# A change to a kernel

A Trainium2 kernel in Tile. Each change is traced through the code before it is run; then its result is given, and at the end why.

## The inputs

From the reference program:

~~~python
D_MODEL = 1024
BATCH = 1
SEQ = 256
DEPTH = 2
N_A_LAYERS = DEPTH // 2
N_B_LAYERS = DEPTH - N_A_LAYERS
PLE_DIM = 256
DN_ALPHA = (2.0 * DEPTH) ** 0.25
DN_BETA = (8.0 * DEPTH) ** -0.25
NORM_EPS = 1e-5
ML_HEADS = 8
ML_QK_DIM = D_MODEL // (2 * ML_HEADS)
ML_V_DIM = D_MODEL // ML_HEADS
ML_CHUNK = 64
ML_Q_END = ML_HEADS * ML_QK_DIM
ML_K_END = 2 * ML_HEADS * ML_QK_DIM
ML_V_END = ML_K_END + ML_HEADS * ML_V_DIM
ML_I_END = ML_V_END + ML_HEADS
ML_F_END = ML_I_END + ML_HEADS
ML_IN_COLS = ML_F_END + D_MODEL
MLA_HEADS = 8
MLA_NOPE_DIM = 128
MLA_ROPE_DIM = 64
MLA_V_DIM = 128
MLA_KV_RANK = 256
MLA_Q_RANK = 384
ROPE_THETA = 10000.0
ATTN_BLOCK = 128
PEER_HEADS = 8
PEER_N_KEYS = 128
PEER_N_EXPERTS = PEER_N_KEYS * PEER_N_KEYS
PEER_KEY_DIM = 256
PEER_HALF = PEER_KEY_DIM // 2
PEER_TOPK = 16
PEER_BLOCK = 128
DEPTH_2 = 1
RET_HEADS = 4
RET_QK_DIM = 128
RET_V_DIM = 256
RET_CHUNK = 128
RET_QK_W = RET_HEADS * RET_QK_DIM
RET_V_W = RET_HEADS * RET_V_DIM
def setup_inputs(seed=0):
    out = dict(first_inputs(seed))
    for name, value in second_inputs(seed + 1).items():
        if name != "x":
            out[name + "_2"] = value
    return out
def setup_inputs(seed=0):
    import zlib
    import numpy as np
    out = dict(_drawn_inputs(seed))
    spreads = {}
    factors = {'kv_norm_g': 4.924, 'b_q_norm_g': 6.532, 'na_rel_bias_2': 8.0, 'ffn2_post_norm_2': 3.654}
    for name, (base, spread) in spreads.items():
        noise = np.random.default_rng([zlib.crc32(name.encode()), seed]).standard_normal(out[name].shape)
        drawn = base * np.exp(spread * noise) if base else spread * noise
        out[name] = __import__('jax').numpy.asarray(drawn.astype(out[name].dtype))
    for name, factor in factors.items():
        out[name] = (out[name] * factor).astype(out[name].dtype)
    return out
~~~

## The kernel

This version passes the check below. Parts that the changes do not touch are left out, as marked.

~~~python
import math
from contextlib import ExitStack
import numpy as np
import concourse.bass as bass
import concourse.tile as tile
from concourse import mybir
F32 = mybir.dt.float32
F32R = mybir.dt.float32r
F16 = mybir.dt.float16
I32 = mybir.dt.int32
U32 = mybir.dt.uint32
AF = mybir.ActivationFunctionType
ALU = mybir.AluOpType
AX = mybir.AxisListType.X
PSUM = bass.MemoryType.PSUM
P = 128
D = 1024
S = 256
NT = S // P
KC = D // P
# ... lines 21 to 50 left out
def units_mlstm(i):
# ... lines 52 to 59 left out
    return out + wo[KC - TAIL:] + n_units(i["ple_w_proj"][0])
# ... lines 61 to 66 left out
def units_peer(i, layer):
    out = t_units(i["peer_w_q"][layer])
    u = i["peer_u"][layer].reshape(P, P, KC, P).transpose(0, 3, 2, 1)
    out += [b.reshape(P, -1) for b in u]
    return out + n_units(i["peer_v"][layer]) + n_units(i["ple_w_gate"][layer])
def units_mla(i):
# ... lines 73 to 91 left out
    return out + of["wo"][KC - TAIL:] + n_units(i["ple_w_proj"][1])
# ... lines 93 to 164 left out
    at = np.where(inside, ri * 31 + ci, 15 * 31)
# ... lines 166 to 169 left out
class Stream:
    def __init__(self, k, pool, tag, size, widths, src, raw=3, parts=3):
        self.pool = pool
        self.k, self.tag, self.size, self.widths, self.src = k, tag, size, widths, src
# ... lines 174 to 195 left out
    def load(self, i):
        n, w = (i - self.borrow.start) % (self.raw + len(self.lent_raws)) - self.raw, self.widths[i]
        t = self.lent_raws[n] if i in self.borrow and n >= 0 else self.tile(i, "raw", F32, self.raw)
        self.k.tc.keep_in_program_order(self.k.nc.sync.dma_start(out=t[:, :w], in_=self.src[i, :, :w]))
# ... lines 200 to 224 left out
    def begin(self, i):
# ... lines 226 to 228 left out
        k.nc.gpsimd.dma_start(out=lo[:, :w], in_=self.src[i, :, :w], accum_op=ALU.add)
        self.begun[i] = lo
    def fill(self):
        while self.done < min(self.n, self.target()):
            ring = self.ring(self.done)
            if ring is None:
# ... lines 235 to 246 left out
    def next(self, hold=False):
        if not hold:
            self.oldest = self.i
        self.fill()
        self.i += 1
        return self.parts.pop(self.i - 1)
# ... lines 253 to 255 left out
class Keys(Stream):
    def __init__(self, k, pool, layer, room):
        super().__init__(k, pool, "k", P, [P] * 16, None)
        self.room = room
        for i in range(0, 16, 4):
            c = slice(16 * layer + i, 16 * layer + i + 4)
# ... lines 262 to 264 left out
class Net:
    def __init__(self, tc, ctx, ins, widths, out):
        self.tc, self.nc, self.a, self.out = tc, tc.nc, ins, out
        self.n = 0
        self.late = []
        self.gp = ctx.enter_context(tc.tile_pool(name="gp", bufs=1))
        self.dp = ctx.enter_context(tc.tile_pool(name="dp", bufs=1, space=bass.MemoryType.DRAM))
        self.pp = ctx.enter_context(tc.tile_pool(name="pp", bufs=1, space=PSUM))
        nc = self.nc
        self.w = Stream(self, ctx.enter_context(tc.tile_pool(name="wp", bufs=1)), "w", UNIT, sum(widths, []), ins["wst"])
        self.until = 0
        self.x = [self.gp.tile([P, D], F32, tag=f"x{i}", name=f"x{i}") for i in range(NT)]
        self.ident = self.gp.tile([P, P], F32, tag="ident", name="ident")
        self.mhalf = self.gp.tile([P, 16], F32, tag="mhalf", name="mhalf")
        nc.vector.memset(self.mhalf, -0.5)
        self.scratch = self.gp.tile([P, 1], F32, tag="scratch", name="scratch")
    def start(self, first, gain):
        nc = self.nc
        with self.tc.tile_pool(name="start", bufs=1) as pool:
            nc.scalar.copy(self.mhalf[:, :1], self.mhalf[:, 1:2])
            self.w.load_ahead()
            t = self.t(pool, [P, KC, S], "xTin")
            for k in range(0, KC, 2):
                nc.scalar.dma_start(out=t[:, k:k + 2], in_=self.a["xT"][:, k:k + 2])
            nc.scalar.dma_start(out=self.ident, in_=self.a["ident"])
            if gain is None:
                self.xT = self.new_xT()
                for k in range(0, KC, 2):
                    c = slice(k, k + 2)
                    (nc.scalar.copy if k else nc.vector.tensor_copy)(self.xT[0][:, c], t[:, c])
                    nc.vector.tensor_tensor(self.xT[1][:, c], t[:, c], self.xT[0][:, c].bitcast(F32), op=ALU.subtract)
                    self.w.fill()
            else:
                self.load_x()
                g = self.bcast(pool, gain, D, "preg")
                for ti in range(NT):
                    self.pre_rms(pool, ti, g)()
            if first != STAGES[0]:
                if gain is None:
                    self.load_x()
    def expect(self, func):
        self.tc.keep_in_program_order(self.nc.scalar.activation(self.scratch, self.mhalf[:, :1], func))
    def more(self, pool, tail=TAIL, until=None):
        new = lambda i, x: self.t(pool, [P, UNIT], f"more{x}", F32R, bufs=tail)
        self.w.extend(Ring(tail, new), until or self.until)
    def in_order(self):
        return self.tc.manual_schedule(engines={mybir.EngineType.DVE})
    def load_x(self):
        for i in range(NT):
            self.load(self.x[i], self.a["x"][i * P:(i + 1) * P, :], self.nc.sync)
    def nm(self, s):
        self.n += 1
        return f"{s}_{self.n}"
    def t(self, pool, shape, tag, dt=F32, bufs=1):
        return pool.tile(shape, dt, tag=tag, name=self.nm(tag), bufs=bufs)
    def ps(self):
        return self.pp.tile([P, 512], F32, tag="ps", name=self.nm("ps"), bufs=4)
    def ac(self):
        return self.pp.tile([P, 512], F32, tag="acc", name=self.nm("acc"), bufs=4)
    def acc(self):
        return [[self.ac() for _ in range(2)] for _ in range(NT)]
    def load(self, out, in_, queue=None):
        d = (queue or self.nc.gpsimd).dma_start(out=out, in_=in_)
        if queue is self.nc.sync:
            self.tc.keep_in_program_order(d)
    def const(self, name, shape, pool):
        t = pool.tile(shape, F32, tag="c_" + name, name=self.nm("c_" + name), bufs=1)
        self.load(t, self.a[name])
        return t
    def bcast(self, pool, ap, n, tag, queue=None):
        t = self.t(pool, [P, n], tag)
        self.load(t, bass.AP(tensor=ap.tensor, offset=ap.offset, ap=[[0, P], [1, n]]), queue)
        return t
    def split(self, src, hi, lo, pool=False):
        self.nc.scalar.copy(hi, src)
        (self.nc.gpsimd if pool else self.nc.vector).tensor_tensor(lo, src, hi.bitcast(F32), op=ALU.subtract)
    def mm(self, ps, a, b, start, stop):
        mm = self.nc.tensor.matmul
        mm(ps, a[0], b[0], start=start, stop=False)
        mm(ps, a[0], b[1], start=False, stop=False)
        mm(ps, a[1], b[0], start=False, stop=stop)
# ... lines 346 to 351 stand in the diff
        for g in range(0, n, 4):
            m = min(4, n - g)
            ps = self.ps()
            for j in range(m):
                nc.tensor.transpose(ps[:, j * P:(j + 1) * P], src[:, (g + j) * P:(g + j + 1) * P], self.ident)
            v = ps[:, :m * P].rearrange("p (c t) -> p c t", c=m)
            hi = xT[0][:, c0 + g:c0 + g + m, ti * P:(ti + 1) * P]
            lo = xT[1][:, c0 + g:c0 + g + m, ti * P:(ti + 1) * P]
            self.split(v, hi, lo)
    def rstd(self, pool, var, n, eps, more=None):
        t = self.t(pool, [P, n], "rstd", bufs=4)
        if more is None:
            self.nc.vector.tensor_scalar_add(t, var, float(eps))
        else:
            self.nc.vector.tensor_scalar(t, var, more, float(eps), op0=ALU.add, op1=ALU.add)
        self.nc.gpsimd.tensor_tensor(t, t, self.mhalf[:, :n], op=ALU.pow)
        return t
    def cols(self, ps, xT, unit, nk=KC):
        w = [u.rearrange("p (k c) -> p k c", k=nk) for u in unit]
        for k in range(nk):
            self.mm(ps[:, :S], (w[0][:, k], w[1][:, k]), (xT[0][:, k], xT[1][:, k]), k == 0, k == nk - 1)
    def cols_late(self, ps, xT, unit):
        mm = self.nc.tensor.matmul
        w = [u.rearrange("p (k c) -> p k c", k=KC) for u in unit]
# ... lines 376 to 381 stand in the diff
        if done:
            self.w.tail_at(self.w.i + nk)
        if before:
            self.rows_head(acc, xT)
        if then:
            then()
        for k in range(TAIL if before else 0, n):
            self.rows_k(acc, xT, k, self.w.next(), k == 0, k == nk - 1)
        if done:
            self.rows_tail(acc, [(xT, k) for k in range(n, nk)], n == 0, done)
        return acc
    def rows_tail(self, acc, parts, start, done):
        n = len(parts)
        ws = [self.w.next(hold=j > 0) for j in range(n)]
        for ti in range(NT):
            steps = done(ti, acc[ti])
            for h in range(2):
                for j, (xT, k) in enumerate(parts):
                    self.rows_k(acc, xT, k, ws[j], start and j == 0, j == n - 1, (ti,), (h,))
                next(steps)
            if ti:
                self.late.pop(0)()
            self.late.append(next(steps))
        for _ in range(n):
            self.w.release()
    def flush(self):
        while self.late:
            self.late.pop(0)()
    def rows_head(self, acc, xT):
        ws = [self.w.next(hold=k > 0) for k in range(TAIL)]
        for ti in range(NT):
            if ti:
                self.flush()
            for k in range(TAIL):
                self.rows_k(acc, xT, k, ws[k], k == 0, False, (ti,))
                if ti == NT - 1:
                    self.w.release()
    def rows_k(self, acc, xT, k, w, start, stop, tiles=range(NT), halves=range(2)):
        mm = self.nc.tensor.matmul
        for ti in tiles:
            hi, lo = (x[:, k, ti * P:(ti + 1) * P] for x in xT)
            for a, b, first, last in ((hi, 0, start, False), (hi, 1, False, False), (lo, 0, False, stop)):
                for h in halves:
                    mm(acc[ti][h], a, w[b][:, h * 512:(h + 1) * 512], start=first, stop=last)
    def halves(self, t):
        return [t[:, :512], t[:, 512:]]
    def to_xT(self, ti, src):
        if ti == 0:
            self.xT = self.new_xT()
        for h, s in enumerate(self.halves(src)):
            self.transpose_split(s, self.xT, ti, 4 * h, 4)
    def layer_norm(self, pool, gb):
        nc = self.nc
        g, b = (self.halves(t) for t in gb)
        def done(ti, acc):
            x = self.x[ti]
            st = self.t(pool, [P, 2, 6], "lnst", bufs=2)
            for h, xh in enumerate(self.halves(x)):
                nc.vector.scalar_tensor_tensor(xh, xh, ALPHA, acc[h], op0=ALU.mult, op1=ALU.add)
                nc.vector.bn_stats(st[:, h], xh)
                yield
            mv = self.t(pool, [P, 2], "lnmv", bufs=2)
            nc.vector.bn_aggr(mv, st.rearrange("p a b -> p (a b)"))
            r = self.rstd(pool, mv[:, 1:2], 1, LN_EPS)
            for h, xh in enumerate(self.halves(x)):
                nc.vector.scalar_tensor_tensor(xh, xh, mv[:, 0:1], g[h], op0=ALU.subtract, op1=ALU.mult)
            for h, xh in enumerate(self.halves(x)):
                nc.vector.scalar_tensor_tensor(xh, xh, r, b[h], op0=ALU.mult, op1=ALU.add)
            yield lambda: self.to_xT(ti, x)
        return done
    def pre_rms(self, pool, ti, g):
        nc = self.nc
        y = self.t(pool, [P, D], "rmsy", bufs=2)
# ... lines 455 to 461 left out
    def post_rms(self, pool, g, factor, pre):
        nc = self.nc
        def done(ti, acc):
# ... lines 465 to 474 left out
            for h, yh in enumerate(self.halves(y)):
                xh = self.halves(x)[h]
                nc.vector.scalar_tensor_tensor(xh, yh, r, xh, op0=ALU.mult, op1=ALU.add)
                if pre is None:
                    nc.sync.dma_start(out=self.out[ti * P:(ti + 1) * P, h * 512:(h + 1) * 512], in_=xh)
            yield self.pre_rms(pool, ti, pre) if pre is not None else (lambda: None)
        return done
    def log_sigmoid(self, pool, z, n):
# ... lines 483 to 493 left out
        for d in (13, 11, 9, 7, 5, 3):
            v.scalar_tensor_tensor(p, p, 1.0 / d, s, op0=ALU.add, op1=ALU.mult)
        v.scalar_tensor_tensor(q, p, 1.0, w, op0=ALU.add, op1=ALU.mult)
        v.tensor_scalar_min(o, z, 0.0)
        v.scalar_tensor_tensor(o, q, -2.0, o, op0=ALU.mult, op1=ALU.add)
        return o
    def mlstm(self, gain):
        nc, v, tc = self.nc, self.nc.vector, self.tc
        mm = nc.tensor.matmul
        with tc.tile_pool(name="ml", bufs=1) as pool, self.in_order():
# ... lines 504 to 506 left out
            def values(ks):
                for k in ks:
                    self.rows_k(acc, self.xT, k, self.w.next(), k == 0, k == KC - 1)
# ... lines 510 to 516 left out
            w = [u.rearrange("p (k c) -> p k c", k=KC) for u in self.w.next()]
            ps = self.ps()
            for k in range(KC):
                self.mm(ps[:16, :S], (w[0][:, k], w[1][:, k]), (self.xT[0][:, k], self.xT[1][:, k]), k == 0, k == KC - 1)
# ... lines 521 to 523 left out
            def rounded(src, shape, tag):
                t = self.t(pool, shape, tag, F32R)
                nc.scalar.copy(t, src)
# ... lines 527 to 540 left out
            values(range(ML_GATES + 1, KC - 1))
# ... lines 542 to 544 left out
            values(range(KC - 1, KC))
            qT = self.t(pool, [P, 2, 4, S], "qT", F32R)
            kT = self.t(pool, [P, 2, 4, S], "kT", F32R)
            def keep_values():
                for ti in range(NT):
                    for h in range(2):
                        c = slice(h * 512, (h + 1) * 512)
                        self.split(acc[ti][h], vh[:, 0, ti, c], vh[:, 1, ti, c])
            def pair(j, between=None):
                for dst, scale in ((qT, 1.0), (kT, 0.125)):
                    ps = self.ps()
                    self.cols(ps, self.xT, self.w.next())
# ... lines 557 to 559 left out
                    nc.scalar.mul(dst[:, 0, j], ps[:, :S], scale)
                    v.scalar_tensor_tensor(dst[:, 1, j], ps[:, :S], scale, dst[:, 0, j].bitcast(F32), op0=ALU.mult, op1=ALU.subtract)
            pair(0, keep_values)
            ps = self.ps()
            for n in range(NT + 1):
# ... lines 565 to 567 left out
                for j, (a, b) in enumerate(steps):
                    mm(ps[:, n * 8:(n + 1) * 8], a, b, start=j == 0, stop=j == len(steps) - 1)
# ... lines 570 to 572 left out
            spans = (slice(0, P), slice(P, P + S))
            at = self.t(pool, [H8, 384], "at")
            ps = self.ps()
            for n, (m, rc) in enumerate(((uptor, 0), (afterr, 0), (uptor, 1))):
                c = slice(n * P, (n + 1) * P)
                for part in range(2):
                    mm(ps[:H8, c], lfr[:, part, rc * 8:(rc + 1) * 8], m, start=part == 0, stop=part == 1)
                v.tensor_tensor(at[:, c], zT[:8, rc * P:(rc + 1) * P], ps[:H8, c], op=ALU.add if n == 1 else ALU.subtract)
# ... lines 581 to 587 left out
            def s_decay(h):
                pd = self.ps()
                for part in range(2):
                    mm(pd[:, :384], selr[:, h * P:(h + 1) * P], aT[:, part], start=part == 0, stop=False)
                mm(pd[:, :384].rearrange("p (a b) -> p a b", a=3)[:, ::2], identr, causr, start=False, stop=True)
                m, bias = small("m"), small("bias")
                for ti in range(NT):
                    v.tensor_reduce(m[:, ti:ti + 1], pd[:, spans[ti]], axis=AX, op=ALU.max)
                v.tensor_tensor(m, m, own[:, :, h], op=ALU.add)
# ... lines 597 to 604 left out
            def s_scores(h):
                wt, em = st[h]
                pb = slice(64 * (h % 2), 64 * (h % 2) + 64)
                ps = self.ps()
                den = small("den")
                for ti in range(NT):
# ... lines 611 to 613 left out
                    self.mm(o, q, k, True, True)
# ... lines 615 to 630 left out
            def s_out(h):
                PT, inv = st[h]
                po = self.ps()
                hc = slice(h * P, (h + 1) * P)
                for ti in range(NT):
                    for si in range(ti + 1):
                        j = ti + si
                        self.mm(po[:, ti * P:(ti + 1) * P], [PT[:, p, j * P:(j + 1) * P] for p in range(2)],
# ... lines 639 to 664 left out
            def beside(what, n):
# ... lines 666 to 671 left out
                self.rows_k(acc[what], xT, n, self.w.next(), n == 0, what == "og" and n == KC - 1)
                if what == "og" and n == KC - 1:
                    for ti in range(NT):
                        for h in range(2):
                            c = slice(h * 512, (h + 1) * 512)
# ... lines 677 to 682 left out
                todo = list(todo)
                if step == 2:
                    self.load_x()
                if step == 0:
                    hng = self.bcast(pool, self.a["a_hn_g"], D, "hng", nc.sync)
                if step == 3:
                    pT = self.load_pT(pool, 0)
                if step == 10:
                    pT = self.split_pT(pool, pT)
                if step == 3:
                    gb = [self.bcast(pool, self.a[n][0, 0], D, n, queue=nc.sync) for n in ("ln_g", "ln_b")]
                for s in reversed(range(len(stages))):
                    if 0 <= step - s < H8:
                        stages[s](step - s)
                    if todo and s < 5:
                        beside(*todo.pop(0))
            self.rows_tail(acc["wo"], [(hT, k) for k in range(KC - TAIL, KC)], False, self.layer_norm(pool, gb))
            self.proj(pT)
    def topk16(self, rest, vals, idx, src):
        v, n = self.nc.vector, src.shape[-1]
        c = n / 960 + 0.07
        v.max(vals[:, :8], src)
        yield c
        v.max_index(idx[:, :8], vals[:, :8], src)
        yield c
        v.match_replace(rest[:, :n], vals[:, :8], src, LOWEST)
        yield c
        v.max(vals[:, 8:], rest[:, :n])
        yield c
        v.max_index(idx[:, 8:], vals[:, 8:], rest[:, :n])
        yield c
    def peer(self, layer, gain):
        nc, v, tc = self.nc, self.nc.vector, self.tc
        mm = nc.tensor.matmul
        with tc.tile_pool(name="pr", bufs=1) as pool:
            big = self.t(pool, [P, P, S], "big")
            front = ExitStack()
            proj = [self.room(big, n) for n in (10, 11)]
            for ti in range(NT):
                for h in range(2):
                    nc.scalar.copy(self.halves(proj[ti])[h], self.projected[ti][h])
            spill = []
            ip = front.enter_context(tc.tile_pool(name="ix", bufs=1))
            idx = [self.t(ip, [P, S], f"idx{n}", F16) for n in range(2)]
            gT = self.t(ip, [P, 2, S], "gT", F16)
            inner = ExitStack()
            tk = inner.enter_context(tc.tile_pool(name="tk", bufs=1))
            keys = Keys(self, tk, layer, big[:, 48:56].rearrange("p b t -> p (b t)").rearrange("p (i n) -> p i n", i=16))
            iota = self.t(tk, [P, P], "iota")
            nc.gpsimd.dma_start(out=iota, in_=self.a["iota"])
            ready = [0]
            steps = self.select(tk, big, ready, idx, gT, iota)
            self.w.spare = lambda n: self.t(ip if n else self.gp, [P, UNIT], "x1", F32R)
            first = self.w.i + 16
            self.w.lend([self.room(big, n) for n in range(14, 14 + LENT)], range(first, first + SELECT))
            self.w.on_dma = set(range(first + 1, first + SELECT, 2)) | set(range(first + SELECT + 1, first + P - 8, 3))
            sc = self.scores_of(big)
            st = {}
            def s_query(hc):
                ps = self.ps()
                self.cols(ps, self.xT, self.w.next())
                q = self.t(tk, [P, 2, S], "q", F32R, bufs=2)
                self.split(ps[:, :S], q[:, 0], q[:, 1])
                spend(steps, 0.4)
                st[hc] = q, keys.next()
            def s_score(hc):
                q, w = st.pop(hc)
                ps = self.ps()
                for ti in range(NT):
                    c = slice(ti * P, (ti + 1) * P)
                    self.mm(ps[:, c], (q[:, 0, c], q[:, 1, c]), w, True, True)
                nc.scalar.copy(sc[:, :, hc], ps[:, :S].rearrange("p (i n) -> p i n", i=NT))
                ready[0] = hc + 1
                spend(steps, 0.5)
# ... lines 757 to 764 stand in the diff
                    inner.close()
                    gates.pool = inner.enter_context(tc.tile_pool(name="gt", bufs=1))
                    now["start"] = b
                    gates.lent = first + SELECT
                    raw = self.t(gates.pool, [P, UNIT], "wraw")
                    self.w.lend([raw], range(max(self.w.loaded, first + SELECT), first + P))
                if b == P - 2:
# ... lines 772 to 779 stand in the diff
            def s_second(i):
                if i < 16:
                    s_score(i)
                if 1 <= i <= 4:
                    spill.append(self.spill(waits[i - 1]))
                if i == 8:
                    now["gates"] = Gates(self, big, idx, gT, iota)
            with self.in_order():
                skew([s_first, lambda i: None, s_second], 18)
                for b in range(2, P):
                    block(b)
            gates = now["gates"]
# ... lines 792 to 799 stand in the diff
            vp = front.enter_context(tc.tile_pool(name="vp", bufs=1))
            self.more(vp, 1, self.until - KC)
            acc = self.acc()
            Ws = self.t(self.gp, [P, 2, 2, WB, S], "xT", F32R)
            n = P // WB
            def s_split(g):
                W[g] = [Ws[:, g % 2, p] for p in range(2)]
                self.split(big[:, g * WB:(g + 1) * WB], *W[g])
            def s_out(g):
                for j in range(WB):
                    b = g * WB + j
                    self.rows_k(acc, W[g], j, self.w.next(), b == 0, b == P - 1)
            for g in range(n - 1):
                s_split(g + 1)
                s_out(g)
                if g == 2:
                    gb = [self.bcast(vp, self.a[x][layer, 1], D, x, nc.gpsimd) for x in ("ln_g", "ln_b")]
                    self.x = [self.gp.tile([P, D], F32, tag=f"x{i}", name=self.nm("x")) for i in range(NT)]
                    for ti in range(NT):
                        nc.gpsimd.dma_start(out=self.x[ti], in_=spill[ti])
            parts = [(W[n - 1], j) for j in range(WB)]
            for j in range(WB - TAIL):
                self.rows_k(acc, *parts[j], self.w.next(), False, False)
            self.rows_tail(acc, parts[WB - TAIL:], False, self.layer_norm(vp, gb))
            front.close()
        self.ple(gain, spill[NT:])
    def spill(self, t):
        out = self.dp.tile([P, D], F32, tag=self.nm("sp"), name=self.nm("sp"))
        self.nc.sync.dma_start(out=out, in_=t)
        return out
    def room(self, big, n):
        return big[:, 4 * n:4 * n + 4].rearrange("p b t -> p (b t)")
    def proj(self, pT):
        acc = self.acc()
        ws = [self.w.next(hold=k > 0) for k in range(2)]
        for ti in range(NT):
            for k in range(2):
                self.rows_k(acc, pT, k, ws[k], k == 0, k == 1, (ti,))
        self.flush()
        self.w.release()
        self.projected = acc
    def load_pT(self, pool, layer):
        src = self.t(pool, [P, 2, S], "pin")
        self.load(src, self.a["pT"][layer], self.nc.sync)
        return src
    def split_pT(self, pool, src):
        pT = self.new_xT(pool, "pT", 2)
        self.tc.keep_in_program_order(self.nc.scalar.copy(pT[0], src))
        self.nc.vector.tensor_tensor(pT[1], src, pT[0].bitcast(F32), op=ALU.subtract)
        return pT
    def scores_of(self, big):
        return big[:, P - 16:, :].rearrange("p b t -> p (b t)").rearrange("p (i h n) -> p i h n", i=NT, h=16)
    def activate(self, big, gates, late, b, ps):
        nc = self.nc
        t0 = gates.tokens if gates else 0
        if t0:
            y = gates.rooms[b % 2] if b < P - 1 else self.t(gates.pool, [P, UNIT], "wraw")
            nc.scalar.activation(y[:, :t0], ps[:, :t0], AF.Gelu)
            late.append((big[:, b, :t0], y[:, :t0]))
        if t0 < S:
            nc.scalar.activation(big[:, b, t0:], ps[:, t0:S], AF.Gelu)
    def joins(self, late):
        while late:
            dst, y = late.pop()
            self.nc.vector.tensor_tensor(dst, y, dst, op=ALU.mult)
    def select(self, tk, big, ready, idx, gT, iota):
        nc, v = self.nc, self.nc.vector
        sc = self.scores_of(big)
        hits = big[:, P - 24:P - 20, :].rearrange("p h t -> p (h t)").bitcast(F16)
        hits4 = hits.rearrange("p (r b d) -> p r b d", b=8, d=2)
        hits3 = hits.rearrange("p (h a b) -> p h a b", h=H8, a=16)
        rest = big[:, P - 25]
        tv = self.t(tk, [P, NT, H8, 16], "tv")
        tp = self.t(tk, [P, NT, H8, 16], "tp", U32)
        ri = self.t(tk, [P, NT, 2, H8, 16], "ri", F16)
        for h in range(H8):
            while ready[0] < 2 * h + 2:
                yield None
            for ti in range(NT):
                vals = self.t(tk, [P, 2, 16], "vals", bufs=2)
                ix = self.t(tk, [P, 2, 16], "ix", U32, bufs=2)
                for c in range(2):
                    yield from self.topk16(rest, vals[:, c], ix[:, c], sc[:, ti, 2 * h + c])
                v.tensor_copy(ri[:, ti, :, h], ix)
                cand = big[:, P - 27 + ti].rearrange("p (a b) -> p a b", a=16)
                v.tensor_tensor(cand, vals[:, 0].unsqueeze(2).to_broadcast([P, 16, 16]),
                                vals[:, 1].unsqueeze(1).to_broadcast([P, 16, 16]), op=ALU.add)
                yield 0.4
                yield from self.topk16(rest, tv[:, ti, h], tp[:, ti, h], cand.rearrange("p a b -> p (a b)"))
        iota16 = self.t(tk, [P, 8, 2], "iota16", F16)
        v.tensor_copy(iota16, iota[:, :16].rearrange("p (b d) -> p b d", d=2))
        for ti in range(NT):
            gates = big[:, P - 20:P - 18].rearrange("p b t -> p (b t)")[:, :3 * P].rearrange("p (c k) -> p c k", c=3)
            e = gates[:, 2].rearrange("p (h k) -> p h k", h=H8)
            v.tensor_tensor(e, tv[:, ti], tv[:, ti, :, 0:1].to_broadcast([P, H8, 16]), op=ALU.subtract)
            nc.scalar.activation(e, e, AF.Exp)
            yield 0.2
            for c in range(2):
                at = self.t(tk, [P, H8, 16], "at", U32)
                if c == 0:
                    v.tensor_single_scalar(at, tp[:, ti], 4, op=ALU.logical_shift_right)
                else:
                    v.tensor_single_scalar(at, tp[:, ti], 15, op=ALU.bitwise_and)
                at2 = self.t(tk, [P, P, 2], "at2", F16)
                v.tensor_copy(at2, at.rearrange("p h k -> p (h k)").unsqueeze(2).to_broadcast([P, P, 2]))
                yield 0.5
                for g in range(2):
                    r = slice(64 * g, 64 * g + 64)
                    v.tensor_tensor(hits4[:, r], at2[:, r].unsqueeze(2).to_broadcast([P, 64, 8, 2]),
                                    iota16.unsqueeze(1).to_broadcast([P, 64, 8, 2]), op=ALU.is_equal)
                    yield 0.7
                    h = slice(4 * g, 4 * g + 4)
                    v.tensor_tensor(hits3[:, h], hits3[:, h], ri[:, ti, c, h].unsqueeze(2).to_broadcast([P, 4, 16, 16]), op=ALU.mult)
                    yield 0.7
                o = gates[:, c].rearrange("p (h k) -> p h k", h=H8)
                for h in range(0, H8, 4):
                    v.tensor_reduce(o[:, h:h + 4], hits3[:, h:h + 4], axis=AX, op=ALU.add)
                    yield 1.1
            z = self.t(tk, [P, H8], "z8")
            v.tensor_reduce(z, e, axis=AX, op=ALU.add)
            v.reciprocal(z, z)
            v.tensor_tensor(e, e, z.unsqueeze(2).to_broadcast([P, H8, 16]), op=ALU.mult)
            yield 2.0
            yield 2.0
            ps = self.ps()
            for c in range(3):
                nc.tensor.transpose(ps[:, c * P:(c + 1) * P], gates[:, c], self.ident)
            c = slice(ti * P, (ti + 1) * P)
            for n in range(2):
                nc.scalar.copy(idx[n][:, c], ps[:, n * P:(n + 1) * P])
            nc.scalar.mul(gT[:, 0, c], ps[:, 2 * P:3 * P], GATE_SCALE)
            v.scalar_tensor_tensor(gT[:, 1, c], ps[:, 2 * P:3 * P], GATE_SCALE, gT[:, 0, c], op0=ALU.mult, op1=ALU.subtract)
            yield 0.8
    def ple(self, gain, proj):
        nc, v = self.nc, self.nc.vector
        with self.tc.tile_pool(name="ple", bufs=1) as pool:
            self.more(pool, PLE_TAIL)
            pp = [self.t(pool, [P, D], f"pp{ti}") for ti in range(NT)]
            pre = None
            def loads():
# ... lines 940 to 942 left out
                if gain is not None:
                    pre = self.bcast(pool, gain, D, "preg", nc.sync)
            def done(ti, acc):
                sg = self.t(pool, [P, D], "sg", bufs=2)
                x = self.x[ti]
                for h, s in enumerate(self.halves(sg)):
                    nc.scalar.activation(s, acc[h], AF.Sigmoid)
                    v.tensor_tensor(s, s, self.halves(pp[ti])[h], op=ALU.mult)
                    v.tensor_tensor(self.halves(x)[h], self.halves(x)[h], s, op=ALU.add)
                    yield
                yield self.pre_rms(pool, ti, pre) if pre is not None else (lambda: self.to_xT(ti, x))
            self.rows(self.xT, KC, done, True, loads)
    def rope_tables(self, pool):
# ... lines 956 to 964 left out
        big = 12582912.0
        v.tensor_scalar_mul(kk, ang, 1.0 / (2 * PI))
        v.tensor_scalar_add(kk, kk, big)
        v.tensor_scalar_add(kk, kk, -big)
# ... lines 969 to 971 left out
        v.scalar_tensor_tensor(r, kk, -c1, ang, op0=ALU.mult, op1=ALU.add)
        v.scalar_tensor_tensor(r, kk, -c2, r, op0=ALU.mult, op1=ALU.add)
        v.scalar_tensor_tensor(r, kk, -c3, r, op0=ALU.mult, op1=ALU.add)
# ... lines 975 to 978 left out
        v.tensor_scalar(ab, ab, -1.0, PI / 2, op0=ALU.mult, op1=ALU.add)
# ... lines 980 to 983 left out
    def rotate(self, pool, p1, p2, cos, sin, o1, o2):
# ... lines 985 to 991 left out
        v.tensor_tensor(c, c, d, op=ALU.add)
        self.split(a, *o1)
        self.split(c, *o2)
    def softmax(self, pool, tiles):
        nc, v = self.nc, self.nc.vector
        mx, sm = (self.t(pool, [P, NT], x, bufs=4) for x in ("smx", "ssm"))
        for i, s in enumerate(tiles):
            v.tensor_reduce(mx[:, i:i + 1], s, axis=AX, op=ALU.max, negate=True)
# ... lines 1000 to 1003 left out
    def mla(self, gain):
        nc, v, tc = self.nc, self.nc.vector, self.tc
        with tc.tile_pool(name="mla", bufs=1) as pool:
# ... lines 1007 to 1010 left out
            cos, sin = next(rope)
# ... lines 1012 to 1015 left out
            def narrow(n, per, gain):
                ps = [self.ac() for _ in range(NT)]
                def part(u, unit, ti):
                    w = [x.rearrange("p (k c) -> p k c", k=per) for x in unit]
                    c = slice(ti * P, (ti + 1) * P)
                    for j in range(per):
                        k = u * per + j
                        self.mm(ps[ti][:, :n], (xT[0][:, k, c], xT[1][:, k, c]), (w[0][:, j], w[1][:, j]), k == 0, k == KC - 1)
                first = TAIL if self.late else 0
                ws = [self.w.next(hold=u > 0) for u in range(first)]
                for ti in range(NT):
                    if ti:
                        self.flush()
                    for u, unit in enumerate(ws):
                        part(u, unit, ti)
                        if ti == NT - 1:
                            self.w.release()
                for u in range(first, KC // per):
                    unit = self.w.next()
                    for ti in range(NT):
                        part(u, unit, ti)
# ... lines 1037 to 1046 left out
            next(rope)
            ckv = narrow(256, 4, kvg)
            next(rope)
# ... lines 1050 to 1053 left out
            for turn in range(2):
                ps = self.ac()
                self.cols(ps, xT, self.w.next())
# ... lines 1057 to 1063 left out
            def up(out, h, nk, xT, w, j, ps=None):
                ps = ps or self.ps()
                for k in range(nk):
                    self.mm(ps[:, :S], (w[0][:, k, j], w[1][:, k, j]), (xT[0][:, k], xT[1][:, k]), k == 0, k == nk - 1)
                if out is not None:
                    self.split(ps[:, :S], out[:, 0, h], out[:, 1, h])
                return ps[:, :S]
            def beside(what, n):
                if what in ("v", "wo"):
                    if n == 0:
                        acc[what] = self.acc()
                    self.rows_k(acc[what], oT if what == "wo" else ckvT, n, self.w.next(), n == 0, (what, n) == ("v", 1))
                    for ti in range(NT if (what, n) == ("v", 1) else 0):
                        for h in range(2):
                            c = slice(h * 512, (h + 1) * 512)
                            self.split(acc[what][ti][h], vh[:, 0, ti, c], vh[:, 1, ti, c])
                else:
                    nk, per, out, xT = (2, 4, knT, ckvT) if what == "kn" else (3, 2, qnT, cqT)
                    w = [x.rearrange("p (k h c) -> p k h c", k=nk, h=per) for x in self.w.next()]
# ... lines 1083 to 1087 left out
            for half in range(2):
                w = [x.rearrange("p (k h c) -> p k h c", k=3, h=2) for x in self.w.next()]
# ... lines 1090 to 1097 left out
            late = inner.enter_context(tc.tile_pool(name="late", bufs=1))
            scale = 192.0 ** -0.5
            oT = self.new_xT(late, "oT")
            st = {}
            spans = (slice(0, P), slice(P, P + S))
            def s_scores(h):
                pb = slice(32 * (h % 4), 32 * (h % 4) + 32)
                s = self.t(late, [P, 384], "s", bufs=3)
                ps = self.ps()
                for ti in range(NT):
                    o = ps[:, spans[ti]]
                    n = o.shape[-1]
                    c = slice(ti * P, (ti + 1) * P)
                    self.mm(o, (qnT[:, 0, h, c], qnT[:, 1, h, c]), (knT[:, 0, h, :n], knT[:, 1, h, :n]), True, False)
                    for half in range(2):
                        self.mm(o, [qrT[pb, half, p, h // 4, c] for p in range(2)], [krT[pb, half, p, :n] for p in range(2)], False, half == 1)
                for at in (0, 2):
                    c = slice(at * P, (at + 1) * P)
                    v.scalar_tensor_tensor(s[:, c], ps[:, c], scale, causal, op0=ALU.mult, op1=ALU.add)
                nc.scalar.mul(s[:, P:2 * P], ps[:, P:2 * P], scale)
                st[h] = s
            def s_soft(h):
                self.softmax(late, [st[h][:, c] for c in spans])
            def s_turn(h):
# ... lines 1122 to 1125 left out
                PT = self.t(late, [P, 2, 3 * P], "PT", F32R, bufs=3)
                self.split(ps[:, :3 * P], PT[:, 0], PT[:, 1])
                st[h] = PT
            def s_out(h):
                PT = st.pop(h)
                po = self.ps()
                hc = slice(h * P, (h + 1) * P)
                self.mm(po[:, :S], (vh[:, 0, 0, hc], vh[:, 1, 0, hc]), (PT[:, 0, :S], PT[:, 1, :S]), True, False)
                self.mm(po[:, P:S], (vh[:, 0, 1, hc], vh[:, 1, 1, hc]), (PT[:, 0, S:], PT[:, 1, S:]), False, True)
# ... lines 1135 to 1137 left out
            for step, todo in enumerate(MLA_BESIDE):
                if step == 3:
                    pT = self.load_pT(late, 1)
                if step == 7:
                    pT = self.split_pT(late, pT)
                if step == 2:
                    gb = [self.bcast(late, self.a[n][1, 0], D, n, queue=nc.sync) for n in ("ln_g", "ln_b")]
# ... lines 1145 to 1150 left out
            self.rows_tail(acc["wo"], [(oT, k) for k in range(KC - TAIL, KC)], False, self.layer_norm(late, gb))
            self.proj(pT)
            inner.close()
    def ffn(self, n, gain):
        nc, v, tc = self.nc, self.nc.vector, self.tc
        with tc.tile_pool(name="ffn", bufs=1) as pool:
            self.more(pool, FF_TAIL)
            hT = {}
            def s_in(j):
                pg, pu = self.ps(), self.ps()
                for p in (pg, pu):
                    self.cols(p, self.xT, self.w.next())
# ... lines 1163 to 1178 left out
            for what, j in ffn_order():
                if what == "out":
                    acc = acc or self.acc()
                    t, k = hT.pop(j)
                    self.rows_k(acc, t, k, self.w.next(), j == 0, False)
                    continue
                s_in(j)
                if j == FF_FIRST:
                    s_first(first)
                    post = self.bcast(pool, self.a[f"ffn{n}_post_norm_2"], D, "postg", nc.gpsimd)
                    pre = self.bcast(pool, gain, D, "preg", nc.gpsimd) if gain is not None else None
            self.rows_tail(acc, list(hT.values()), False, self.post_rms(pool, post, 0.5, pre))
    def mix(self, gain):
        nc, v, tc = self.nc, self.nc.vector, self.tc
        with tc.tile_pool(name="mix", bufs=1) as pool:
# ... lines 1194 to 1196 left out
            with tc.tile_pool(name="ret", bufs=1) as rp:
                self.retention(rp, y, nqk)
            post = self.bcast(pool, self.a["mix_post_norm_2"], D, "postg", nc.gpsimd)
            pre = self.bcast(pool, gain, D, "preg", nc.gpsimd) if gain is not None else None
            with tc.tile_pool(name="na", bufs=1) as np_:
                self.neighborhood(np_, y, nqk, self.post_rms(pool, post, 1.0, pre))
    def retention(self, pool, y, nqk):
        nc, v = self.nc, self.nc.vector
        xT = self.xT
# ... lines 1206 to 1221 left out
        for k in range(TAIL, KC):
            self.rows_k(acc, xT, k, self.w.next(), False, k == KC - 1)
            h = k - TAIL
            if h < 4:
                v.tensor_scalar_mul(dec[:, h], gaps[0], lg[:, h:h + 1])
                v.scalar_tensor_tensor(dec[:, h], gaps[1], lg[:, 4 + h:5 + h], dec[:, h], op0=ALU.mult, op1=ALU.add)
                nc.scalar.activation(dec[:, h], dec[:, h], AF.Exp)
        vh = self.t(pool, [P, 2, NT, D], "rvh", F32R)
        for ti in range(NT):
            for h in range(2):
                c = slice(h * 512, (h + 1) * 512)
                self.split(acc[ti][h], vh[:, 0, ti, c], vh[:, 1, ti, c])
        rT = self.t(pool, [P, 2, 2, 2, 2, S], "rT", F32R)
        for g in range(2):
            for m in range(2):
                pr = []
                for _ in range(2):
                    ps = self.ps()
                    self.cols(ps, xT, self.w.next())
# ... lines 1241 to 1248 left out
        def s_scores(h):
            pb = slice(64 * (h % 2), 64 * (h % 2) + 64)
            f = self.t(pool, [P, NT, S], "stf", bufs=2)
            for si in range(NT):
                c = slice(si * P, (si + 1) * P)
                ps = self.ps()
                for half in range(2):
                    self.mm(ps[:, :S], [rT[pb, 0, h // 2, half, p, c] for p in range(2)], [rT[pb, 1, h // 2, half, p] for p in range(2)], half == 0, half == 1)
# ... lines 1257 to 1260 left out
        def s_out(h):
            ST = st.pop(h)
            pss = []
            for ti in range(NT):
                c = slice(ti * P, (ti + 1) * P)
                ps = self.ps()
                for si in range(NT):
                    self.mm(ps[:, :S], [ST[:, p, si, c] for p in range(2)], [vh[:, p, si, h * S:(h + 1) * S] for p in range(2)], si == 0, si == 1)
# ... lines 1269 to 1276 left out
        def s_beside(h):
            for j in (2 * h, 2 * h + 1):
                ps = self.ac()
                self.cols(ps, xT, self.w.next())
# ... lines 1281 to 1283 left out
    def neighborhood(self, pool, y, nqk, done):
        nc, v = self.nc, self.nc.vector
        xT = self.xT
# ... lines 1287 to 1295 left out
        ps = [self.ac() for _ in range(NT)]
        for u in range(4):
            w = [x.rearrange("p (k c) -> p k c", k=2) for x in self.w.next()]
            for ti in range(NT):
                c = slice(ti * P, (ti + 1) * P)
                for j in range(2):
                    k = u * 2 + j
                    self.mm(ps[ti], (xT[0][:, k, c], xT[1][:, k, c]), (w[0][:, j], w[1][:, j]), k == 0, k == KC - 1)
# ... lines 1304 to 1308 left out
        each = [(ti, h, slice(h * 512, (h + 1) * 512)) for ti in range(NT) for h in range(2)]
        def beside():
            for what in range(3):
                acc = self.acc()
                for k in range(KC):
                    self.rows_k(acc, yT if what == 1 else xT, k, self.w.next(), k == 0, k == KC - 1)
# ... lines 1315 to 1317 left out
                    if k == KC - 1:
# ... lines 1319 to 1326 left out
        def s_scores(h):
            load_bias(h + 2)
            pb = slice(64 * (h % 2), 64 * (h % 2) + 64)
            s = self.t(pool, [P, NT, S], "ns", bufs=4)
            ps = self.ps()
            for ti in range(NT):
                c = slice(ti * P, (ti + 1) * P)
                self.mm(ps[:, ti * S:(ti + 1) * S], [qT[pb, p, h // 2, c] for p in range(2)], [kT[pb, p, h // 2] for p in range(2)], True, True)
            flat = lambda t: t.rearrange("p i k -> p (i k)")
            v.scalar_tensor_tensor(flat(s), ps, 0.125, flat(bias.pop(h)), op0=ALU.mult, op1=ALU.add)
# ... lines 1337 to 1348 left out
        def s_out(h):
            PT = st.pop(h)
            po = self.ps()
            pair, half = slice(h // 2 * P, (h // 2 + 1) * P), slice(64 * (h % 2), 64 * (h % 2) + 64)
            for si in range(NT):
                self.mm(po[:, :S], (vh[:, 0, si, pair], vh[:, 1, si, pair]), [PT[:, p, si * S:(si + 1) * S] for p in range(2)], si == 0, si == 1)
            self.split(po[half, :S], oT[0][half, h // 2], oT[1][half, h // 2])
        stages = [s_scores, s_soft, s_turn, s_out]
        for step in range(H8 + 4):
# ... lines 1358 to 1360 left out
            next(more)
            next(more)
# ... lines 1363 to 1365 left out
        def merge(ti, acc):
            for h in range(2):
                c = slice(h * 512, (h + 1) * 512)
                v.tensor_tensor(sg[:, ti, c], sg[:, ti, c], acc[h], op=ALU.mult)
                v.tensor_tensor(merged[:, ti, c], merged[:, ti, c], sg[:, ti, c], op=ALU.add)
                yield
            yield lambda: self.transpose_split(merged[:, ti], mT, ti, 0, KC)
        self.rows(oT, 4, merge)
        self.rows(mT, KC, done, True)
# ... lines 1375 to 1379 left out
class Gates:
# ... lines 1381 to 1385 left out
    def __init__(self, k, big, idx, g, iota):
        self.k, self.big, self.idx, self.g = k, big, idx, g
# ... lines 1388 to 1393 left out
        self.made, self.ps = {}, {}
    def make(self, m):
        k, tt, n = self.k, self.k.nc.vector.tensor_tensor, self.TB // 2
        t = slice(m * self.TB, (m + 1) * self.TB)
# ... lines 1398 to 1405 left out
    def product(self, g):
        k, mm = self.k, self.k.nc.tensor.matmul
        hot = self.made[g * self.TJ // self.TB]
        ps = k.ps()
        for j in range(self.TJ):
            m, odd = divmod((g * self.TJ + j) % self.TB, 2)
            for p in range(2):
                mm(ps[:, j * P:(j + 1) * P], hot[:, 0, m, :, odd], hot[:, 1 + p, m, :, odd], start=p == 0, stop=p == 1)
        self.ps[g] = ps
    def join(self, g, blocks, done):
        nc, TJ = self.k.nc, self.TJ
        t = slice(g * TJ, (g + 1) * TJ)
        ps = self.ps[g].rearrange("p (t b) -> p b t", t=TJ)
        dst = self.big[:, :blocks, t] if done else self.big[:, blocks:, t]
        if done and blocks:
            nc.vector.scalar_tensor_tensor(dst, ps[:, :blocks], 1.0 / GATE_SCALE, dst, op0=ALU.mult, op1=ALU.mult)
        if not done:
            assert self.k.w.done >= self.lent
            if blocks < P:
                nc.scalar.mul(dst, ps[:, blocks:], 1.0 / GATE_SCALE)
# ... lines 1426 to 1447 left out
def spend(steps, budget):
    while budget > 0:
        c = next(steps, False)
        if c is False:
            return True
        if c is None:
# ... lines 1454 to 1471 left out
def host_arrays(inputs, stages=STAGES):
# ... lines 1473 to 1480 left out
    arrays = {
        "wst": wst,
        "x": x,
        "xT": np.ascontiguousarray(x.T.reshape(KC, P, S).transpose(1, 0, 2)),
# ... lines 1485 to 1508 left out
~~~

## The check

Each version is built for the chip and then run in the instruction-level simulator with its race detector on. The run must end, and the outputs must be finite and agree with the reference within bounds. A version can fail by a data race, a semaphore race, a deadlock, NaN or inf, wrong values, a read of memory that it has not written, or a refusal by the build. The simulator fills memory that was never written with NaN and refuses most reads of bytes that still belong to an earlier tile. Tile gives a tile its slot at its first write; tiles of one tag take their slots in the order in which the code first writes them, while other ready work may be reordered; a deadlock over slots is found when the kernel is built. The race detector takes semaphore waits and drains, with what follows from them, as order. Queue order serves between TensorE's matmuls and transposes, except in the row-tile case below; on another engine it does not order a compute instruction's write after an earlier compute instruction's read, whatever the distance. It also counts as data races, when nothing orders them, two engines on one PSUM bank and 32-partition quadrant, reads included; two matmuls from different row tiles of one tiling mode into one bank and quadrant; and two Pool instructions in which different Q7 cores both read or both write the same 16 partitions, the cores being counted from each operand's start partition. A wait on an engine's compute instruction covers its earlier compute instructions. Most reads of SBUF or PSUM bytes last written under another tensor's name are refused, padding included.

## Change 1, to the kernel above

~~~diff
--- before.py
+++ after.py
@@ -346,6 +346,8 @@
     def new_xT(self, pool=None, tag="xT", chunks=KC, bufs=1):
         pool = pool or self.gp
         t = self.t(pool, [P, 2, chunks, S], tag, F32R, bufs=bufs)
+        if tag == "xT":
+            self.both = t
         return t[:, 0], t[:, 1]
     def transpose_split(self, src, xT, ti, c0, n):
         nc = self.nc
@@ -376,6 +378,13 @@
         steps = [(0, k, part) for k in range(KC) for part in range(2)] + [(1, k, 0) for k in range(KC)]
         for n, (of, k, part) in enumerate(steps):
             mm(ps[:, :S], w[of][:, k], xT[part][:, k], start=n == 0, stop=n == len(steps) - 1)
+    def cols_both(self, ps, unit):
+        mm = self.nc.tensor.matmul
+        w = [u.rearrange("p (k c) -> p k c", k=KC) for u in unit]
+        for k in range(KC):
+            mm(ps, w[0][:, k], self.both[:, :, k], start=k == 0, stop=k == KC - 1)
+        for k in range(KC):
+            mm(ps[:, :S], w[1][:, k], self.xT[0][:, k], start=False, stop=k == KC - 1)
     def rows(self, xT, nk=KC, done=None, before=False, then=None):
         acc = self.acc()
         n = nk - self.w.rings[1].size if done else nk
@@ -757,8 +766,15 @@
             now, late = {"last": None, "start": None}, []
             def block(b):
                 ps = self.pp.tile([P, 512], F32, tag="acc", name=self.nm("ub"), bufs=4)
-                self.cols_late(ps, self.xT, self.w.next())
                 gates, start = now["gates"], now["start"]
+                both = start is not None
+                if both:
+                    self.cols_both(ps, self.w.next())
+                else:
+                    self.cols_late(ps, self.xT, self.w.next())
+                if now["last"] and now["last"][2]:
+                    o = now["last"][1]
+                    v.tensor_tensor(o[:, :S], o[:, :S], o[:, S:], op=ALU.add)
                 if start is not None:
                     gates.upto(b - 1, Gates.STEPS / (P - 2 - start))
                 elif spend(steps, 1.75):
@@ -772,8 +788,8 @@
                     gates.rest(b - 1)
                 self.joins(late)
                 if now["last"]:
-                    self.activate(big, gates, late, *now["last"])
-                now["last"] = b, ps
+                    self.activate(big, gates, late, *now["last"][:2])
+                now["last"] = b, ps, both
             def s_first(i):
                 s_query(i) if i < 16 else block(i - 16)
             waits = self.x + proj
@@ -792,8 +808,11 @@
             WB = 4
             W = {0: [self.t(self.gp, [P, WB, S], f"x{p}", F32R) for p in range(2)]}
             self.split(big[:, :WB], *W[0])
+            b, ps, both = now["last"]
+            if both:
+                v.tensor_tensor(ps[:, :S], ps[:, :S], ps[:, S:], op=ALU.add)
             self.joins(late)
-            self.activate(big, gates, late, *now["last"])
+            self.activate(big, gates, late, b, ps)
             self.joins(late)
             inner.close()
             front.close()
~~~

### Trace

1. The hunks in order.
   - `new_xT`: keeps the parent tile `[P, 2, chunks, S]` in `self.both` when the tag is "xT".
   - `cols_both`: a new product into one PSUM bank. It uses 8 matmuls of 512 columns, then 8 of 256.
   - `block(b)`: chooses `cols_both` once `now["start"]` is set. It adds a VectorE `tensor_tensor` on the previous bank, folding columns 256..511 into 0..255.
   - `now["last"]`: becomes a triple, of which `activate` gets `[:2]`.
   - After the loop: the same fold is applied to the last bank before the last `activate`.

2. Does `self.both` name the same bytes as `self.xT`? `new_xT` returns `t[:, 0], t[:, 1]` of the tile that it stores. `to_xT` does `self.xT = self.new_xT()` at `ti == 0`. The printed calls with another tag ("pT", "oT") do not touch `self.both`. In `peer`, `xT` comes from the previous layer norm's `to_xT`. Its second half is written in `flush`, before the first query. `Ws` takes the "xT" tag through `self.t`, not `new_xT`, and only after the last block. `pre_rms` is partly left out, but it does not come between the query and the blocks. Index 0 is hi and index 1 is lo, so `self.both[:, :, k]` is `[P, 2, 256]`, hi then lo. Its writers are the `split` calls under that tile. The names agree.

3. Matmul shapes and size. The output `ps` is `[P, 512]` fp32, which is 2048 bytes and exactly one bank. The moving operand has 2 × 256 = 512 elements per partition, the limit for one matmul. Its partitions come from dim 0, and the later dims step along the row. `w[0][:, k]` is `[P, 128]`, as in `cols_late`. Both operands are F32R. This is legal by size.

4. Accumulation bits. At k = 0 `start` is True: the bank's bits are cleared and all 512 columns are written. For k = 1..7 every column is added to. The second loop has `start=False` and adds `w_lo·x_hi` to columns 0..255. Does `stop=True` at the end of the first loop close the group too early? The Trainium skill's PSUM page says `last_mm` behaves as flag 0 and that the bits stay set until the next `first_mm` on that bank. So the second loop adds. Columns 0..255 hold `hi·hi + lo·x_hi` and columns 256..511 hold `hi·x_lo`. Their sum equals the three products of `cols_late`. The arithmetic is sound provided the fold is done.

5. The control path. `block(0)` is called from `s_first(16)`. `now["gates"]` is set in `s_second(8)`, and with a skew of two stages that is step 10, before step 16. Reading `now["gates"]` before the product is therefore safe. In the early trips `start` is None, so `both` is False, `cols_late` runs and `now["last"] = b, ps, False`. The trip that finishes `steps` sets `now["start"] = b` late, while its local `both` is still False. The next trip, b+1, has `both` True, but `now["last"][2]` is False, so no fold is made on bank b, rightly. At b+2 the fold hits bank b+1, and `activate` then reads columns below 256 of it. At b = 127, block 126 is folded, and block 127 is folded after the loop. Each `both` bank is folded exactly once.

6. Slots and order. Tag "acc" has 4 slots, and at most two blocks are live: the current one and `last`. The fold of b-1 depends on block b-1's matmuls and Gelu depends on the fold. Tile draws both edges on the same tile, so TensorE, VectorE and ScalarE do not meet in that bank. `in_order` fixes VectorE's order. The fold stands before `gates.upto`, and the fold's producer is an earlier TensorE group that waits for none of the gate work of block b. No cycle appears.

7. The new VectorE operand: `v.tensor_tensor(o[:, :S], o[:, :S], o[:, S:], op=ALU.add)`. The output is fp32 in PSUM, a 4-byte write, which is allowed, and it matches its first input exactly. The inputs are `o[:, :S]` and `o[:, S:]`, and `o` is `now["last"][1]`, that is `self.pp.tile([P, 512], F32, tag="acc", ...)` from the PSUM pool. Both tensor inputs are in PSUM. Is that allowed? The PSUM page of the Trainium skill states that a VectorE instruction may take at most one tensor input from PSUM, and that a second one reads as zeros on the chip without an error. Its exceptions are pointer scalars and two match-instruction pairs; a `tensor_tensor` with a `[P, 256]` second operand is neither.

8. Does other printed code offer a way out? The other VectorE calls that read PSUM pair it with SBUF: `xh` with `acc[h]`, `zT` with `ps[:H8, c]`, `ps[:, :P...]` with `dst` in `big`, and `sg` with `acc[h]`. None takes two PSUM tensors. Nothing in the diff copies one half to SBUF first.

9. What follows from the rule. The operand is illegal wherever a both-block is folded, and the last fold after the loop has the same form. If the build tests operands against the rule, it stops there, before any run. If it lets the instruction through and the run follows the chip, the `hi·x_lo` term is dropped in every both-block. The values stay finite and differ by about the rounding of x to F32R before Gelu. The size of that error against the bound cannot be formed from the printed lines.

10. Other places. `b, ps, both = now["last"]` rebinds names whose old values are not used afterwards. No new SBUF is taken. No never-written bytes are read: all 512 columns are written at k = 0, and the fold runs only where `both` is True.

11. Weighing. Slots, order, bits and names close. The one fault is the `tensor_tensor` with two PSUM inputs, certain on every schedule. An operand outside the hardware rule would be met first at the build, so a refusal there is the forecast. Finite wrong values are the next possibility, if the build does not check.

Verdict before the run: the build refuses it (chance of passing: 14 in 100).

### Result

The version was refused by the build.

~~~text
AssertionError: tensor_tensor: in0 and in1 cannot both be in PSUM; an instruction reads at most one non-scalar input from PSUM (copy one to SBUF first)
  line 1525, in kernel: emit(tc, ctx, ins, widths, out)
  line 1483, in emit: net.peer(int(s[4]), gain)
  line 806, in peer: block(b)
  line 777, in block: v.tensor_tensor(o[:, :S], o[:, :S], o[:, S:], op=ALU.add)
~~~

## Trying a fix

Step 7 found this fault: the message's `in0` and `in1` are `o[:, :S]` and `o[:, S:]` at line 777. The fold after the loop repeats it. Both need one half in SBUF; the activation's own scratch `y` adds no new tag.

~~~diff
--- before.py
+++ after.py
@@ -774,6 +774,5 @@
                     self.cols_late(ps, self.xT, self.w.next())
                 if now["last"] and now["last"][2]:
-                    o = now["last"][1]
-                    v.tensor_tensor(o[:, :S], o[:, :S], o[:, S:], op=ALU.add)
+                    self.fold_halves(gates, *now["last"][:2])
                 if start is not None:
                     gates.upto(b - 1, Gates.STEPS / (P - 2 - start))
@@ -811,5 +810,5 @@
             b, ps, both = now["last"]
             if both:
-                v.tensor_tensor(ps[:, :S], ps[:, :S], ps[:, S:], op=ALU.add)
+                self.fold_halves(gates, b, ps)
             self.joins(late)
             self.activate(big, gates, late, b, ps)
@@ -878,4 +877,8 @@
         if t0 < S:
             nc.scalar.activation(big[:, b, t0:], ps[:, t0:S], AF.Gelu)
+    def fold_halves(self, gates, b, ps):
+        y = gates.rooms[b % 2] if b < P - 1 else self.t(gates.pool, [P, UNIT], "wraw")
+        self.nc.scalar.copy(y[:, :S], ps[:, S:])
+        self.nc.vector.tensor_tensor(ps[:, :S], ps[:, :S], y[:, :S], op=ALU.add)
     def joins(self, late):
         while late:
~~~

ScalarE copies the small `hi·x_lo` half to SBUF, so each fold reads one PSUM tensor. The scratch for block b was last joined one trip earlier, and Gelu rewrites it only after the fold. No tag is added; block 127 takes `wraw` twice in turn. The risk is that `gates.rooms` is made in left-out lines: it is likely at least 256 wide and free before the first tokens. A pass is more likely than not. Chance of passing: 77 in 100.

The patched version stopped with an error in the simulator.

~~~text
RuntimeError: I-4126: start=False matmul into ub_441_4106 outside an open accumulation group in that PSUM bank (none started, already stopped, or the data belongs to another group): missing start=True?
~~~

### A second try, on top of the first

The refusal by the build is gone: the kernel built and ran, so the first try cured that fault and one that it hid now shows. In `cols_both` the eighth matmul of the first loop, at `k == KC - 1`, has `stop=True` and closes the group on the bank. The second loop then issues matmuls with `start=False` into `ps[:, :S]`. The first of these is what the message describes as I-4126 into `ub_441_4106`, "already stopped" among its listed cases. Step 4 judged that early stop harmless by the chip's flags, but the simulator requires an open group. A repair can keep one group open over all 16 matmuls; `start=True` would discard the sums. Only the last matmul of the second loop may stop it.

~~~diff
--- before.py
+++ after.py
@@ -383,5 +383,5 @@
         w = [u.rearrange("p (k c) -> p k c", k=KC) for u in unit]
         for k in range(KC):
-            mm(ps, w[0][:, k], self.both[:, :, k], start=k == 0, stop=k == KC - 1)
+            mm(ps, w[0][:, k], self.both[:, :, k], start=k == 0, stop=False)
         for k in range(KC):
             mm(ps[:, :S], w[1][:, k], self.xT[0][:, k], start=False, stop=k == KC - 1)
~~~

The group opens at k = 0 on all 512 columns and stops on the second loop's last matmul over 256 of them. The printed `s_out` of `mla` and `s_decay` also stop on a subset of the opened columns and read the rest, and they pass. The arithmetic is unchanged. What remains is the first try's risk, since the run may have stopped before any fold: the width and lifetime of `gates.rooms` rest on left-out lines. Chance of passing: 82 in 100.

The patched version passed the check.

The run confirms the two patches together: the folds through SBUF, and one group held open until the second loop stops it. It passed the check and was not run on a chip. The first patch cures the double PSUM read. The second changes only a flag that the chip treats as 0: on a chip the sums are the same with and without it, and it only quiets the simulator's group rule. The price is a ScalarE copy per fold. `gates.rooms` was guessed at from left-out lines, and so is the read after `s_out` in `mla`.

## Why change 1 failed

The rule is the one that step 7 takes from the Trainium skill's PSUM page: a VectorE instruction may take at most one tensor input from PSUM. Before the change `cols_late` summed all three products in the same 256 columns of the bank, so no fold was needed and Gelu read the sum directly.

A second rule concerns accumulation. For the matmuls of this kernel, the simulator accepts `start=False` only while a group is open in that PSUM bank, and `stop=True` closes the group. `cols_late` kept this rule, since its single loop stops only at `len(steps) - 1`. On the chip the stop flag has no such effect, by the page that step 4 cites, so this second fault is one for the simulator alone.

On a chip. The build refuses this version, so no program exists and nothing reaches a chip.

The trace in hindsight. The forecast of a refusal by the build was right, and step 7 decided it.

Step 8 is false in one quotation: "`ps[:, :P...]` with `dst` in `big`". The code reads `ps[:, :blocks]`. Its first sentence is also too wide: in `s_decay`, `v.tensor_reduce(m[:, ti:ti + 1], pd[:, spans[ti]], axis=AX, op=ALU.max)` reads PSUM alone. Its conclusion, that no printed call takes two PSUM tensors, holds.

The first result settles step 9's open question: the build does test the operands. Step 4 is right about the chip's flags but does not ask whether the simulator lets a closed group be continued. Step 11 therefore goes too far with "The one fault is the `tensor_tensor` with two PSUM inputs": the early `stop=True` was a second one, hidden until the kernel could be built.

The patched version keeps the places of the folds and the triple in `now["last"]`, so its pass agrees with the control path of step 5 and the sums of step 4. Step 2 leans on `pre_rms`, which is partly left out.

To carry over. When a VectorE instruction takes two tensor inputs, check which pool each comes from: at most one may lie in PSUM, so the other has to come from SBUF, for example by a copy made first. When one accumulation is split over several loops, check also that only its last matmul has `stop=True`: here the simulator refused to continue a closed group.
